# A change to a kernel

A Trainium2 kernel in Tile. Each change is traced through the code before it is run; then its result is given, and at the end why.

## The inputs

From the reference program:

~~~python
D_MODEL = 1024
BATCH = 1
SEQ = 512
DEPTH = 1
GLA_HEADS = 4
GLA_DK = 128
GLA_DV = 256
GLA_GATE_RANK = 16
GLA_GATE_NORM = 16.0
GLA_CHUNK = 64
SWA_HEADS = 16
SWA_KV_HEADS = 4
SWA_HEAD_DIM = 64
SWA_WINDOW = 128
SWA_BLOCK = 128
ROPE_THETA = 500000.0
ROPE_DIM = SWA_HEAD_DIM // 4
PEER_HEADS = 8
PEER_NKEYS = 128
PEER_EXPERTS = PEER_NKEYS * PEER_NKEYS
PEER_QDIM = 256
PEER_TOPK = 16
PEER_TOKEN_BLOCK = 128
NORM_EPS = 1e-6
GLA_KW = GLA_HEADS * GLA_DK
GLA_VW = GLA_HEADS * GLA_DV
SWA_QW = SWA_HEADS * SWA_HEAD_DIM
SWA_KVW = SWA_KV_HEADS * SWA_HEAD_DIM
IN_SPLITS = (GLA_KW, GLA_KW, GLA_VW, GLA_VW, GLA_GATE_RANK, SWA_QW, SWA_KVW, SWA_KVW, D_MODEL, D_MODEL)
IN_WIDTH = sum(IN_SPLITS)
IN_SPLIT_POINTS = tuple(int(v) for v in np.cumsum(IN_SPLITS)[:-1])
kernel_name = 'hybrid_gla_swa_sink_peer'
_drawn_inputs = setup_inputs
def setup_inputs(seed: int = 0) -> dict:
    key = jax.random.key(seed)
    ks = jax.random.split(key, 17)
    f32 = jnp.float32
    nrm = lambda k, shape, scale: jax.random.normal(k, shape, f32) * scale
    return {
        'x': nrm(ks[0], (BATCH, SEQ, D_MODEL), 1.0),
        'norm_mix_g': 1.0 + nrm(ks[1], (DEPTH, D_MODEL), 0.02),
        'w_in': nrm(ks[2], (DEPTH, D_MODEL, IN_WIDTH), D_MODEL ** -0.5),
        'w_gk2': nrm(ks[3], (DEPTH, GLA_GATE_RANK, GLA_KW), GLA_GATE_RANK ** -0.5),
        'b_gk': nrm(ks[4], (DEPTH, GLA_KW), 0.1),
        'gla_norm_g': 1.0 + nrm(ks[5], (DEPTH, GLA_DV), 0.02),
        'q_norm_g': 1.0 + nrm(ks[6], (DEPTH, SWA_HEAD_DIM), 0.02),
        'k_norm_g': 1.0 + nrm(ks[7], (DEPTH, SWA_HEAD_DIM), 0.02),
        'attn_sinks': nrm(ks[8], (DEPTH, SWA_HEADS), 0.1),
        'w_branch_a': nrm(ks[9], (DEPTH, GLA_VW, D_MODEL), GLA_VW ** -0.5),
        'w_branch_b': nrm(ks[10], (DEPTH, SWA_QW, D_MODEL), SWA_QW ** -0.5),
        'w_out': nrm(ks[11], (DEPTH, D_MODEL, D_MODEL), D_MODEL ** -0.5),
        'norm_ffn_g': 1.0 + nrm(ks[12], (DEPTH, D_MODEL), 0.02),
        'w_peer_q': nrm(ks[13], (DEPTH, D_MODEL, PEER_HEADS * PEER_QDIM), D_MODEL ** -0.5),
        'peer_sub_keys': nrm(ks[14], (DEPTH, PEER_HEADS, 2, PEER_NKEYS, PEER_QDIM // 2), (PEER_QDIM // 2) ** -0.5),
        'peer_u': nrm(ks[15], (DEPTH, PEER_EXPERTS, D_MODEL), D_MODEL ** -0.5),
        'peer_v': nrm(ks[16], (DEPTH, PEER_EXPERTS, D_MODEL), D_MODEL ** -0.5),
    }
def setup_inputs(seed=0):
    import zlib
    import numpy as np
    out = dict(_drawn_inputs(seed))
    spreads = {}
    factors = {'norm_mix_g': 3.965,
     'b_gk': 4.169,
     'gla_norm_g': 8.0,
     'q_norm_g': 8.0,
     'k_norm_g': 8.0,
     'attn_sinks': 8.0,
     'norm_ffn_g': 8.0,
     'w_peer_q': 3.943,
     'peer_sub_keys': 3.952,
     'peer_u': 4.374,
     'peer_v': 3.92}
    for name, (base, spread) in spreads.items():
        noise = np.random.default_rng([zlib.crc32(name.encode()), seed]).standard_normal(out[name].shape)
        drawn = base * np.exp(spread * noise) if base else spread * noise
        out[name] = __import__('jax').numpy.asarray(drawn.astype(out[name].dtype))
    for name, factor in factors.items():
        out[name] = (out[name] * factor).astype(out[name].dtype)
    return out
~~~

## The kernel

This version passes the check below. Parts that the changes do not touch are left out, as marked.

~~~python
from contextlib import ExitStack
import numpy as np
import concourse.bass as bass
import concourse.tile as tile
from concourse import mybir
from concourse._compat import with_exitstack
F32 = mybir.dt.float32
F32R = mybir.dt.float32r
BF = mybir.dt.bfloat16
I32 = mybir.dt.int32
U32 = mybir.dt.uint32
AF = mybir.ActivationFunctionType
OP = mybir.AluOpType
AX = mybir.AxisListType
PSUM = bass.MemoryType.PSUM
DRAM = bass.MemoryType.DRAM
D = 1024
T = 512
NT = 4
KB = 8
EPS = 1e-6
NEG = -1e30
SM = dict(gmix=(0, 8), gffn=(8, 16), glag=(16, 18), bgk=(18, 22), qg=(22, 86), kg=(86, 150),
          sink=(150, 166), cos=(166, 198), sin=(198, 230))
NSM = 230
WB = (2, 3)
NGA = 6
NXU = 6
XNB = {0: (0, 1, 2, 3), 1: (4, 5), 2: (6, 7)}
RS = (2, 2, 3, 4, 5, 5, 5, 6, 6, 7, 8, 9, 9, 9, 11, 11, 11, 11, 12, 12, 12, 14, 14, 14, 15, 16)
DVELO = 20
NWARM = 11
POOLLO = 6
DS = (1, 3, 5, 7, 9, 11, 13, 16)
LO = ((0, 2, 16, 0), (2, 2, 8, 32), (4, 4, 4, 48), (8, 8, 1, 64))
GH = [[f"gk{h}", f"gq{h}", f"gv{h}", f"gv{h}"] for h in range(4)]
UNITS = (["skv"] * 4 + ["glr"] + ["sq"] * 8 + ["gr"] * 8 + ["gb"] * 8
         + GH[0] + GH[1] + ["wb"] * WB[0] + GH[2] + ["wb"] * (WB[1] - WB[0]) + GH[3] + ["wb"] * (8 - WB[1])
         + ["ga"] * NGA + ["wa", "ga"] * (8 - NGA) + ["wa"] * NGA + ["wo"] * 8 + ["wpq"] * 16)
NB = 128
N0 = 88
NRP = 10
NOO = 4
AHEAD = 3
LEAD = 17
TAIL = 5
SLACK = 3.0
DUTY = 0.97
LAND = 14.0
POOLQ = 9.0
GL = 6
HD = (3, 2, 2, 3, 2, 2, 2, 0, 0)
XG = 24
XR = 128 // XG
XS = -(-128 // XR)
XP_ = XG * XR
TG = 128 + XG
TB = 128 - XG
TD = T - TG
CT, CL = 32, 8
NGR = (TD - 128) // 4
NCT = (TD - 128 - CL) // CT
GA, GB = NCT * 4 * CT, (1 + 128 // CL) * 4 * CL
GO = GA + 4 * CL
assert NCT * CT + CL == TD - 128
CQ = CT // 4
PIECES = [(0, GA, 0, NCT * CT, CT), (GA, GA + GB, NCT * CT, TD, CL)] if CL < CT else [(0, GA + GB, 0, TD, CT)]
PHASES = [(0, N0), (N0, N0 + 20), (N0 + 20, NB)]
KEEP = N0 // 2 - NRP
VORD = [[*range(2 * KEEP, N0), *range(2 * KEEP)] if lo == 0 else [*range(lo, hi)] for lo, hi in PHASES]
QORD = [b // 4 for o in VORD for b in o[::4]]
DENSE = [(kind, b) for (lo, hi), o in zip(PHASES, VORD) for kind in "UV" for b in (range(lo, hi) if kind == "U" else o)]
assert KEEP % 2 == 0 and N0 % 4 == 0
@with_exitstack
def tile_block(ctx, tc, xT, wst, smalls, wgk2, keysT, uT, vv, uv_rows, out):
    nc = tc.nc
    ctx.enter_context(tc.manual_schedule())
    P = ctx.enter_context(tc.tile_pool(name="keep", bufs=1, side="left"))
    PS = ctx.enter_context(tc.tile_pool(name="psum", bufs=1, space=PSUM))
    sF = ctx.enter_context(ExitStack())
    F = sF.enter_context(tc.tile_pool(name="front", bufs=1, side="right"))
    xt = F.tile([128, KB, T], F32, name="xt", tag="gr")
    sm = P.tile([128, NSM], F32, name="sm")
    nc.sync.dma_start(sm, smalls)
    def S(n):
        return sm[:, SM[n][0]:SM[n][1]]
    ones = F.tile([128, 128], F32, name="ones")
    nc.vector.memset(ones, 1.0)
    eps = P.tile([128, 1], F32, name="eps")
    nc.vector.memset(eps, EPS)
    jp = F.tile([128, 128], I32, name="jp")
    nc.gpsimd.iota(jp, pattern=[[1, 128]], base=0, channel_multiplier=-1)
    ident = P.tile([128, 128], F32, name="ident")
    nc.vector.tensor_scalar(ident, jp, 0.0, None, op0=OP.is_equal)
    DR = ctx.enter_context(tc.tile_pool(name="scratch", bufs=1, space=DRAM))
    g3 = DR.tile([NB // 4 * 128 * 512, 1], F32, name="g3")
    zero = F.tile([128, 128], F32, name="zero")
    nc.gpsimd.memset(zero, 0.0)
    zq = [0]
    def zero_fill():
        if zq[0] < 16:
            nc.sync.dma_start(g3.rearrange("(n p a b) c -> n p a (b c)", n=16, p=128, b=128)[zq[0]],
                              zero[:, None, :].to_broadcast([128, 8, 128]))
            zq[0] += 1
    class Stream:
        def __init__(self, nraw, nsp, ahead):
            self.src, self.raw, self.hi, self.sp = [], {}, {}, {}
            self.nraw, self.nsp, self.ahead = nraw, nsp, ahead
            self.nd = self.nh = self.ns = 0
            self.lo_eng = lambda u: nc.gpsimd
            self.defer, self.goal, self.more = False, 0, 0
        def tile(self, tag, dt, u, n):
            k = u - len(UNITS)
            if k >= 0 and k % (n + 1) == n:
                return Dn.tile([128, 1024], dt, name=f"{tag}{u}", tag=tag + "x", bufs=1)
            return P.tile([128, 1024], dt, name=f"{tag}{u}", tag=tag, bufs=n)
        def dmas(self, n):
            while self.nd < min(n, len(self.src)):
                r = self.tile("raw", F32, self.nd, self.nraw)
                if self.nd:
                    nc.sync.dma_start(r, self.src[self.nd])
                self.raw[self.nd] = r
                self.nd += 1
        def first(self, u, j):
            if j == 0:
                self.hi[u] = self.tile("whi", F32R, u, self.nsp)
                self.sp[u] = (self.hi[u], P.tile([128, 1024], F32R, name=f"wlo{u}", tag="wlo", bufs=self.nsp))
                self.nh = self.ns = u + 1
            hi, lo = [x[:, j * 512:(j + 1) * 512] for x in self.sp[u]]
            r = self.raw[u][:, j * 512:(j + 1) * 512]
            nc.scalar.copy(hi, r)
            nc.vector.tensor_tensor(lo, r, hi.bitcast(F32), OP.subtract)
        def his(self, n):
            while self.nh < min(n, len(self.src)):
                u = self.nh
                self.dmas(u + 1)
                hi = self.tile("whi", F32R, u, self.nsp)
                nc.scalar.copy(hi, self.raw[u])
                self.hi[u] = hi
                self.nh += 1
        def splits(self, n):
            while self.ns < min(n, len(self.src)):
                u = self.ns
                self.his(u + 1)
                r, hi = self.raw.pop(u), self.hi.pop(u)
                lo = P.tile([128, 1024], F32R, name=f"wlo{u}", tag="wlo", bufs=self.nsp)
                self.lo_eng(u).tensor_tensor(lo, r, hi.bitcast(F32), OP.subtract)
                self.sp[u] = (hi, lo)
                self.ns += 1
        def get(self, u):
            self.dmas(u + self.nraw + 1)
            self.goal = u + 1 + self.ahead
            self.splits(u + 1 if self.defer else self.goal)
            if self.more:
                self.his(self.goal + self.more)
            self.dmas(u + self.nraw + self.more + 1)
            return self.sp.pop(u)
    st = Stream(3, 3, 2)
    for i in range(len(UNITS)):
        st.src.append(wst[i])
    if uT is not None:
        for kind, b in DENSE:
            st.src.append(uT[b] if kind == "U" else vv[b])
# ... lines 164 to 172 left out
    warm = PS.tile([128, 128], F32, name="warm", tag="S2")
# ... lines 174 to 176 left out
    def unit(name):
        assert UNITS[pos[0]] == name, (UNITS[pos[0]], name, pos[0])
        pos[0] += 1
        return st.get(pos[0] - 1)
    mi, nm = [0], [4]
    def mbank(shape=None, dt=F32):
        mi[0] += 1
        return PS.tile(shape or [128, 512], dt, name=f"mm{mi[0]}", tag=f"M{mi[0] % nm[0]}")
    ones_acc = {}
    def split(hi_ap, lo_ap, src, lo_eng=None, hi_eng=None):
        (hi_eng or nc.scalar.copy)(hi_ap, src)
        (lo_eng or nc.gpsimd).tensor_tensor(lo_ap, src, hi_ap.bitcast(F32), OP.subtract)
    def proj(w, act, n=T, c0=0, bank=None, each=None):
        whi, wlo = w
        ahi, alo = act
        ps = bank if bank is not None else mbank()
        whi = whi.rearrange("p (k c) -> p k c", k=KB)
        wlo = wlo.rearrange("p (k c) -> p k c", k=KB)
        for kb in range(KB):
            for i, (a, b) in enumerate(((whi, ahi), (whi, alo), (wlo, ahi))):
                nc.tensor.matmul(ps[:, :n], a[:, kb, :], b[:, kb, c0:c0 + n],
                                 start=(kb == 0 and i == 0), stop=(kb == KB - 1 and i == 2))
            if each is not None:
                each()
        return ps
    def tproj(w, act, banks, kb0, kk, N, first, last, each=None):
# ... lines 203 to 205 left out
        for k in range(kk):
            kb = kb0 + k
            for t in range(NT):
                if each is not None:
                    each()
                for i, (a, b) in enumerate(((ahi, whi), (alo, whi), (ahi, wlo))):
                    nc.tensor.matmul(banks[t], a[:, kb, t * 128:(t + 1) * 128], b[:, k, :],
                                     start=(first and k == 0 and i == 0),
                                     stop=(last and k == kk - 1 and i == 2))
    def tables(n):
        nc.scalar.preload_act_table_set(n)
    def newton(r, src, sc, m):
        nc.vector.tensor_scalar(m, src, sc, EPS, OP.mult, OP.add)
        nc.vector.tensor_tensor(m, m, r, OP.mult)
        nc.vector.tensor_tensor(m, m, r, OP.mult)
        nc.vector.tensor_scalar(m, m, -0.5, 1.5, OP.mult, OP.add)
        nc.vector.tensor_tensor(r, r, m, OP.mult)
    LNEXP = "natural_log_exp_and_others"
    hhi = P.tile([128, KB, T], F32R, name="hhi", tag="hhi")
    hlo = P.tile([128, KB, T], F32R, name="hlo", tag="hlo")
    sW = ctx.enter_context(ExitStack())
    W = sW.enter_context(tc.tile_pool(name="swa", bufs=1, side="left"))
    Bt = F.tile([128, 4, T], F32, name="Bt", tag="Bt")
# ... lines 229 to 239 left out
    rb = F.tile([128, T], F32, name="rb", tag="rb")
    rt = F.tile([128, 4, NT], F32, name="rt")[:, 0:2]
    def x_norm():
        for kb in range(KB):
            s = W.tile([128, T], F32, name="xsq", tag="t2", bufs=6)
# ... lines 245 to 252 left out
        ssq = PS.tile([128, 512], F32, name="ssq", tag="O")
        sst = PS.tile([128, 512], F32, name="sst", tag="PT")
# ... lines 255 to 262 left out
    H = (hhi, hlo)
    mcur = W.tile([128, 128], U32, name="mcur")
    nc.vector.tensor_scalar(mcur, jp, 0.0, None, op0=OP.is_le)
    mprev = W.tile([128, 128], U32, name="mprev")
    nc.vector.tensor_scalar(mprev, jp, 0.0, None, op0=OP.is_gt)
    fcur = W.tile([128, 128], F32, name="fcur")
    nc.vector.tensor_scalar(fcur, jp, 0.0, None, op0=OP.is_ge)
    fprev = W.tile([128, 128], F32, name="fprev")
    nc.vector.tensor_scalar(fprev, jp, 0.0, None, op0=OP.is_lt)
    mbd = F.tile([128, 128], U32, name="mbd")
    nc.vector.tensor_scalar(mbd, jp, 0.0, None, op0=OP.is_ge)
    nc.vector.memset(mbd[0:64, 64:128], 0)
    qg8 = W.tile([128, 64], F32, name="qg8")
    nc.vector.tensor_scalar(qg8, S("qg"), 0.125, None, op0=OP.mult)
    kgq = W.tile([128, 64], F32, name="kgq")
    nc.vector.tensor_copy(kgq[:, 0:16], S("kg")[:, 0:16])
    nc.vector.tensor_tensor(kgq[:, 16:], S("kg")[:, 16:], qg8[:, 16:], OP.mult)
    nsink = W.tile([128, 16], F32, name="nsink")
# ... lines 281 to 283 left out
    qrot = W.tile([128, 4, NT, 8], F32, name="qrot")
# ... lines 285 to 287 left out
    sq = F.tile([128, NT, 1024], F32, name="sqraw", tag="gb")
    sk = W.tile([128, NT, 256], F32, name="skraw")
    sv = W.tile([128, NT, 256], F32, name="sv")
    qT = F.tile([128, KB, T], F32, name="qT", tag="A16")
    kT = W.tile([128, 2, T], F32, name="kT")
    def heads_norm(raw, nt, t, g):
        nh = 8 // nt
        s = W.tile([128, T], F32, name="hsq", tag="t2", bufs=6)
        r3 = raw.rearrange("p t (h d) -> p (t h) d", d=64)
        r4 = raw.rearrange("p t (h d) -> p t h d", d=64)
        nc.scalar.activation(s.rearrange("p (t x) -> p t x", t=nt), raw, AF.Square)
        ss = W.tile([128, 8], F32, name="hss", tag="hss", bufs=4)
        nc.vector.tensor_reduce(ss, s.rearrange("p (h d) -> p h d", d=64), AX.X, OP.add)
        s1 = W.tile([128, 2, 8], F32, name="hsr", tag="hsr", bufs=4)
# ... lines 302 to 306 left out
        nc.vector.tensor_tensor(r3, r3, g[:, None, :].to_broadcast([128, 8, 64]), OP.mult)
        rotate(r4, [x[:, t:t + nt] for x in (cos, sin, cos, sin)], nt, nh)
    def rotate(r4, tabs, nt, nh):
        x1, x2 = r4[:, :, :, 0:8], r4[:, :, :, 8:16]
        tm = [W.tile([128, NT, 8, 8], F32, name=f"rp{i}", tag="rp", bufs=4)[:, 0:nt, 0:nh] for i in range(4)]
        for i, x in enumerate((x1, x2, x2, x1)):
            nc.vector.tensor_tensor(tm[i], x, tabs[i][:, :, None, :].to_broadcast([128, nt, nh, 8]), OP.mult)
        nc.vector.tensor_tensor(x1, tm[0], tm[1], OP.subtract)
        nc.vector.tensor_tensor(x2, tm[2], tm[3], OP.add)
    def transpose_to(dst, srcs, tag):
        p = PS.tile([128, 512], F32, name="tp", tag=tag)
        for i, s in enumerate(srcs):
            nc.tensor.transpose(p[:, i * 128:(i + 1) * 128], s, ident)
        nc.scalar.copy(dst, p[:, :len(srcs) * 128].rearrange("p (a b) -> p a b", b=128))
    def q_prep(c):
        def tr(t):
            transpose_to(qT[:, 4 * c:4 * c + 4, t * 128:(t + 1) * 128],
                         [sq[:, t, (4 * c + i) * 128:(4 * c + i + 1) * 128] for i in range(4)], "PT" if t % 2 else "O")
        raw = sq[:, :, c * 512:(c + 1) * 512]
        r4 = raw.rearrange("p t (h d) -> p t h d", d=64)
        ss = W.tile([128, NT, 8], F32, name="qss", tag="qss", bufs=3)
        rr = W.tile([128, NT * 8], F32, name="qsr", tag="qss", bufs=3)
        m_ = W.tile([128, NT * 8], F32, name="qsm", tag="qss", bufs=3)
        for t in range(NT):
            s = W.tile([128, T], F32, name="hsq", tag="t2", bufs=6)
# ... lines 332 to 340 left out
        for t in range(0, NT, 2):
            nc.vector.tensor_tensor(r4[:, t:t + 2], r4[:, t:t + 2], rr[:, 8 * t:8 * t + 16].rearrange(
                "p (t h) -> p t h", h=8)[:, :, :, None].to_broadcast([128, 2, 8, 64]), OP.mult)
        yield 4
        rotate(r4, [qrot[:, i] for i in range(4)], NT, 8)
        yield 9
        for t in range(NT):
# ... lines 348 to 351 left out
        def tr(t):
            transpose_to(kT[:, :, t * 128:(t + 1) * 128],
                         [sk[:, t, i * 128:(i + 1) * 128] for i in range(2)], "PT" if t % 2 else "O")
# ... lines 355 to 364 left out
    obh = F.tile([128, KB, T], F32R, name="obh", tag="obh")
    obl = F.tile([128, KB, T], F32R, name="obl", tag="obl")
    F.tile([128, 8], F32, name="fpad")
    def fillers():
        while fill:
            fill.pop(0)()
        st.splits(st.goal)
        st.dmas(st.goal + st.nraw - st.ahead)
    def swa():
        st_ = {}
        def a(i):
            t, kvb, hf = i // 4, (i // 2) % 2, i % 2
            sp = PS.tile([128, 2, 2, 256], F32, name="sp", tag="S2")
# ... lines 378 to 387 left out
            m = W.tile([128, 4, 128], F32, name="sm_", tag="t2", bufs=6)
# ... lines 389 to 397 left out
            stt = W.tile([128, 5, 4], F32, name="stt", tag="stt", bufs=4)
# ... lines 399 to 402 left out
            p = W.tile([128, 4, 128], F32, name="p_", tag="t2", bufs=6)
# ... lines 404 to 410 left out
        def b(i):
            t = i // 4
            p = st_[i]
            pt = PS.tile([128, 4, 128], F32, name="pt", tag="PT")
            for j in range(4):
                nc.tensor.transpose(pt[:, j], p[:, j], ident)
            pc = W.tile([128, 4, 128], F32, name="pc", tag="pc", bufs=2)
            nc.vector.tensor_tensor(pc, pt, fcur[:, None, :].to_broadcast([128, 4, 128]), OP.mult)
            pp = None
            if t:
                pp = W.tile([128, 4, 128], F32, name="pp", tag="pp", bufs=2)
                nc.vector.tensor_tensor(pp, pt, fprev[:, None, :].to_broadcast([128, 4, 128]), OP.mult)
            st_[i] = (pc, pp)
        def c(i):
            t, kvb, hf = i // 4, (i // 2) % 2, i % 2
            pc, pp = st_.pop(i)
            o = PS.tile([128, 2, 128], F32, name="o_", tag="M3" if i % 2 else "O")
            for q, pr in enumerate((pc, pp)[:1 + min(t, 1)]):
                for ab in range(2):
                    kv = kvb * 2 + ab
                    nc.tensor.matmul(o[64 * ab:64 * ab + 64], sv[:, t - q, kv * 64:kv * 64 + 64],
                                     pr[:, 2 * ab:2 * ab + 2, :], start=q == 0, stop=q == min(t, 1))
            return o
        def d(i, o):
            t, kvb, hf = i // 4, (i // 2) % 2, i % 2
            bs = slice(kvb * 4 + hf * 2, kvb * 4 + hf * 2 + 2)
            ts = slice(t * 128, t * 128 + 128)
            split(obh[:, bs, ts], obl[:, bs, ts], o, lo_eng=nc.vector)
# ... lines 439 to 454 left out
    def step(n=1):
        for _ in range(n):
            while side:
                try:
                    next(side[0])
                    break
                except StopIteration:
                    side.pop(0)
    def flush():
        while side:
            step()
    wait = [0]
    def tick():
        wait[0] -= 1
        while wait[0] <= 0 and side:
            try:
                wait[0] += next(side[0]) or 4
            except StopIteration:
                side.pop(0)
        wait[0] = max(wait[0], 0)
    side.append(x_norm())
    def evac(dst, src, t, dve=None):
        if t % 2 if dve is None else dve:
            nc.vector.tensor_scalar(dst, src, rt[:, 0, t:t + 1], None, op0=OP.mult)
        else:
            nc.scalar.activation(dst, src, AF.Copy, scale=rt[:, 0, t:t + 1])
# ... lines 481 to 489 left out
    ps = proj(w, H, bank=PS.tile([128, 2, 512], F32, name="glrp", tag="S2")[:, 0], each=tick)
    glr = W.tile([16, T], F32, name="glr")
    nc.scalar.copy(glr, ps[0:16, :])
    nc.vector.tensor_tensor(glr, glr, rb[0:16, :], OP.mult)
    wg2 = W.tile([16, T], F32, name="wg2")
    nc.sync.dma_start(wg2, wgk2)
    zm = W.tile([128, T], F32, name="zm")
    nc.gpsimd.memset(zm, 1.0)
    nc.gpsimd.memset(zm.rearrange("p (c s) -> p c s", s=64)[:, :, 0:1], 0.0)
    def decay():
        for h in range(4):
            z = PS.tile([128, T], F32, name="z", tag="PT" if h % 2 else "O")
            nc.tensor.matmul(z, wg2[:, h * 128:(h + 1) * 128], glr, start=True, stop=True)
            az = W.tile([128, T], F32, name="az", tag="t2", bufs=6)
# ... lines 504 to 506 left out
            mz = W.tile([128, T], F32, name="mz", tag="t2", bufs=6)
# ... lines 508 to 520 left out
    gr = F.tile([128, KB, T], F32, name="gr", tag="gr")
    NR = 3
    late, fill = [], []
    def gr_act(d):
        fill.append(lambda: nc.scalar.activation(gb[:, d], gr[:, d], AF.Tanh, scale=0.5))
        late.append(d)
    def gr_late():
        while fill:
            fill.pop(0)()
        while late:
            d = late.pop(0)
            nc.vector.scalar_tensor_tensor(gr[:, d], gb[:, d], 1.0, gr[:, d], OP.add, OP.mult)
    for d in range(8):
        w = unit("gr")
        if d == NR:
            flush()
            gb = F.tile([128, KB, T], F32, name="gb", tag="gb")
# ... lines 538 to 562 left out
    G = sG.enter_context(tc.tile_pool(name="gla", bufs=1, side="right"))
    oT = F.tile([128, 8, T], F32, name="oT", tag="A16")
    am = []
    for i in range(2):
        a_ = G.tile([128, NT, 128], F32, name=f"am{i}")
# ... lines 568 to 570 left out
    def rr_step(n=1):
        for _ in range(n):
            if side:
                g = side.pop(0)
                try:
                    next(g)
                    side.append(g)
                except StopIteration:
                    pass
    def mid():
        n = [0]
        def f():
            n[0] += 1
            if n[0] == 4:
                rr_step(1)
        return f
    def gla_units(h):
        for n in ("gk", "gq"):
            w = unit(f"{n}{h}")
            ps = proj(w, H)
            t_ = G.tile([128, T], F32, name=f"{n}{h}", tag=n, bufs=2)
# ... lines 592 to 595 left out
        v = G.tile([128, NT, 256], F32, name=f"v{h}", tag="v", bufs=2)
# ... lines 597 to 604 left out
    SC = 128 ** -0.5
    def gla(h):
        B = Bt[:, h]
# ... lines 608 to 610 left out
        qt = G.tile([128, T], F32, name="qt", tag="qt", bufs=1)
        kt = G.tile([128, T], F32, name="kt", tag="kt", bufs=1)
        tmp = lambda: G.tile([128, T], F32, name="gt", tag="gt", bufs=3)
# ... lines 614 to 625 left out
        dd = G.tile([128, 8], F32, name="dd", tag="dd", bufs=2)
# ... lines 627 to 631 left out
        dt = G.tile([128, NT], F32, name="dt", tag="dt", bufs=2)
# ... lines 633 to 635 left out
        a = PS.tile([128, 2, NT, 128], F32, name="att", tag="S2")
# ... lines 637 to 642 left out
        A = am[h % 2]
# ... lines 644 to 650 left out
        kp = PS.tile([128, 3, 128], F32, name="kp", tag="PT")
        for t in range(3):
            nc.tensor.transpose(kp[:, t], k[:, t * 128:t * 128 + 128], ident)
        ke = G.tile([128, 3, 128], F32, name="ke", tag="ke", bufs=1)
        nc.scalar.copy(ke, kp)
        yield
        s = PS.tile([128, 4, 256], F32, name="st", tag="S2")
# ... lines 658 to 660 left out
        for t in range(3):
            n = G.tile([128, 256], F32, name="state", tag="state", bufs=3)
# ... lines 663 to 668 left out
        for eb in range(2):
            es = slice(eb * 128, eb * 128 + 128)
            o = PS.tile([128, T], F32, name="og", tag="PT" if eb else "O")
# ... lines 672 to 679 left out
        for eb in range(2):
            s_ = G.tile([128, T], F32, name="gsq", tag="gt", bufs=3)
# ... lines 682 to 685 left out
        ss = PS.tile([128, T], F32, name="gss", tag="PT" if h % 2 else "O")
        nc.tensor.matmul(ss, ones, sqs[0], start=True, stop=True)
        tables(LNEXP)
        r = G.tile([128, T], F32, name="grr", tag="gr_", bufs=1)
        nc.scalar.activation(r, ss, AF.Ln, bias=eps, scale=1.0 / 256)
        nc.scalar.activation(r, r, AF.Exp, scale=-0.5)
        newton(r, ss, 1.0 / 256, G.tile([128, T], F32, name="gl", tag="gt", bufs=3))
# ... lines 693 to 696 left out
    def wb_units(ds):
        for d in ds:
            w = unit("wb")
            ps = proj(w, (obh, obl), each=mid())
            nc.vector.scalar_tensor_tensor(gb[:, d], gb[:, d], 1.0, ps, OP.add, OP.mult)
            yield
# ... lines 703 to 721 left out
    gat = F.tile([128, 4, T], F32, name="gat", tag="Bt")
    def ga_unit(d):
        w = unit("ga")
        ps = proj(w, H, each=mid())
        gas[d] = gat[:, d] if d < 4 else gr[:, d - 4]
        nc.vector.tensor_tensor(gas[d], ps, rb, OP.mult)
    def ga_act(d):
        nc.scalar.activation(gas[d], gas[d], AF.Tanh, scale=0.5)
    oah = F.tile([128, KB, T], F32R, name="oah", tag="obh")
    oal = F.tile([128, KB, T], F32R, name="oal", tag="obl")
    def oa_split(d):
        nc.vector.scalar_tensor_tensor(oT[:, d], gr[:, d], 0.5, oT[:, d], OP.mult, OP.mult)
        split(oah[:, d], oal[:, d], oT[:, d], lo_eng=(nc.vector if d % 2 else nc.gpsimd))
# ... lines 735 to 747 left out
    M = sM.enter_context(tc.tile_pool(name="merge", bufs=1, side="right"))
    mh = P.tile([128, KB, T], F32R, name="mh", tag="hhi")
    ml = P.tile([128, KB, T], F32R, name="ml", tag="hlo")
    mrs = {}
    def wa_unit(d):
        w = unit("wa")
        ps = proj(w, (oah, oal))
        r = M.tile([128, T], F32, name="mr", tag="mr", bufs=8)
        nc.vector.scalar_tensor_tensor(r, gas.pop(d), 1.0, ps, OP.add, OP.mult)
        nc.vector.tensor_tensor(r, r, gb[:, d], OP.add)
        mrs[d] = r
# ... lines 759 to 767 left out
    x2 = F.tile([128, KB, T], F32, name="xt2", tag="gr")
    nc.sync.dma_start(x2, xT)
    sM.close()
    bt4 = F.tile([128, 4, T], F32, name="bt4", tag="Bt")
    x1 = F.tile([128, KB, T], F32, name="x1T", tag="A16")
    XP = ctx.enter_context(tc.tile_pool(name="xtok", bufs=1, side="left"))
    ssq = PS.tile([128, 512], F32, name="ssq2", tag="S2")
    xtok = XP.tile([128, D], F32, name="xtok")
    xtk2 = XP.tile([128, D], F32, name="xtk2", tag="xtk2")
    misc = XP.tile([128, 512], F32, name="misc")
    w3 = XP.tile([128, 128], F32, name="w3")
    x2d = DR.tile([XP_, D], F32, name="x2d")
    x1s = DR.tile([128, NT, D], F32, name="x1s")
    x1t = F.tile([128, NT, D], F32, name="x1t", tag="gb")
    sR = ctx.enter_context(ExitStack())
    RA = sR.enter_context(tc.tile_pool(name="work", bufs=1, side="left"))
    def slot(dt=F32, name="oo", n=1024):
        return RA.tile([128, n], dt, name=name, tag="oo", bufs=NOO)
# ... lines 786 to 789 left out
    xuh = F.tile([128, KB, T], F32R, name="xuh", tag="obh")
    xul = F.tile([128, KB, T], F32R, name="xul", tag="obl")
    def x1_tail(d):
        if d >= 6:
            nc.tensor.matmul(ssq, ones, sqs.pop(d), start=(d == 6), stop=(d == 7))
        p = PS.tile([128, NT, 128], F32, name="tp", tag="PT" if d % 2 else "O")
        for t in range(NT):
            nc.tensor.transpose(p[:, t], x1[:, d, t * 128:(t + 1) * 128], ident)
        return p
# ... lines 799 to 815 left out
    xh = P.tile([128, KB, T], F32R, name="xh", tag="hhi")
    xl = P.tile([128, KB, T], F32R, name="xl", tag="hlo")
    tables(LNEXP)
    rb = F.tile([128, T], F32, name="rb2", tag="rb")
# ... lines 820 to 824 left out
    xn0 = F.tile([128, KB, 256], F32, name="xn0", tag="gr")
    XN, XU = (xh, xl), (xuh, xul)
    qpt = [xtk2[:, 0:T], xtk2[:, T:], misc[:, 0:T]]
    hr, qps = {}, {}
    def xn_hi(kb):
        h = bt4[:, kb % 4]
        nc.vector.scalar_tensor_tensor(h, x1[:, kb], S("gffn")[:, kb:kb + 1], rb, OP.mult, OP.mult)
        nc.scalar.copy(xh[:, kb], h)
        hr[kb] = h
    def xn_lo(kb):
        (nc.gpsimd if kb > 3 else nc.vector).tensor_tensor(xl[:, kb], hr[kb], xh[:, kb].bitcast(F32), OP.subtract)
        h = hr.pop(kb)
        nc.scalar.copy(xn0[:, kb, 0:128], h[:, 0:128])
        nc.scalar.copy(xn0[:, kb, 128:128 + XP_].rearrange("p (r t) -> p r t", t=XG),
                       h[:, None, 128:TG].to_broadcast([128, XR, XG]))
    def xtok_fill(dst, c, n, hf):
        p = mbank()
        for i in range(4):
            nc.tensor.transpose(p[0:n, i * 128:(i + 1) * 128], xn0[:, hf * 4 + i, c:c + n], ident)
        nc.scalar.copy(dst[0:n, hf * 512:(hf + 1) * 512], p[0:n, :])
    gate = RA.tile([128, NT, 8, 16], F32, name="gate")
# ... lines 846 to 852 left out
    def top16(jobs):
        for v, ix, src, tmp in jobs:
            nc.vector.max(v[:, 0:8], src)
        for v, ix, src, tmp in jobs:
            nc.vector.max_index(ix[:, 0:8], v[:, 0:8], src)
        for v, ix, src, tmp in jobs:
            nc.vector.match_replace(tmp, v[:, 0:8], src, NEG)
        for v, ix, src, tmp in jobs:
            nc.vector.max(v[:, 8:16], tmp)
        for v, ix, src, tmp in jobs:
            nc.vector.max_index(ix[:, 8:16], v[:, 8:16], tmp)
    nm[0] = 2
    def scores(hp):
        qp = qps.pop(hp)
        sc = PS.tile([128, NT, 128], F32, name="sc", tag=("PT", "O", "M2", "M3")[hp % 4])
# ... lines 868 to 879 left out
    def cands(h):
        top16([(best[:, t, h], posu[:, t, h], cdt[h % 2][:, t], c2t[t]) for t in range(NT)])
    for hp in range(17):
# ... lines 883 to 895 left out
        if hp == 1:
# ... lines 897 to 899 left out
            rtk = RA.tile([128, NT], F32, name="rtk")
            nc.scalar.copy(rtk, ps[:, 0:NT])
        if hp % 2 and hp >= 3:
            cands((hp - 3) // 2)
        if hp == NXU - 1:
# ... lines 905 to 908 left out
            Dn = ctx.enter_context(tc.tile_pool(name="dense", bufs=1, side="right"))
            R = sR.enter_context(tc.tile_pool(name="route", bufs=1, side="left"))
            idf = R.tile([128, NT, 2, 16, 8], BF, name="idf")
            idd = R.tile([128, NT, 16, 8], BF, name="idd")
            iof = R.tile([128, 128], F32, name="iof")
            nc.gpsimd.iota(iof, pattern=[[1, 128]], base=0, channel_multiplier=0, allow_small_or_imprecise_dtypes=True)
            qb = Dn.tile([128, 4096], F32, name="qb", tag="gbuf", bufs=2)
# ... lines 916 to 919 left out
        if hp == 9:
            c16 = R.tile([128, 16, 8], BF, name="c16")
            clo = R.tile([128, 16, 8], BF, name="clo")
# ... lines 923 to 927 left out
    gd = DR.tile([NB // 4, 128, GO], F32, name="gd")
    hs = DR.tile([KEEP, 128, 2 * TD], F32, name="hs")
    eidx, eid2 = [misc[:, a:b].bitcast(I32) for a, b in ((0, 128), (384, 384 + XS))]
    wgt, hd, wgt2, hd2 = [misc[:, a:b] for a, b in ((128, 256), (256, 384), (384 + XS, 384 + 2 * XS),
                                                    (384 + 2 * XS, 384 + 3 * XS))]
    def tree(dst, m):
        for n in (1, 2, 4):
            nc.vector.tensor_tensor(m[:, 0::2 * n], m[:, 0::2 * n], m[:, n::2 * n], OP.add)
            if n < 4:
                yield
        nc.vector.tensor_tensor(dst, m[:, 0], m[:, 8], OP.add)
    pb = R.tile([128, 2, NT, 128], BF, name="pb")
    pbf = pb.rearrange("p s t x -> p s (t x)")
    def kh(v):
        return v.rearrange("p (t k h) -> p t k h", t=NT, h=8)
    def positions():
        pf = posu.rearrange("p t h k -> p (t h k)")
        sl = [slot(dt, "pt_") for dt in (F32, F32, U32)]
        i3, i1, q, q2, m = sl[0][:, 0:512], sl[0][:, 512:], sl[1][:, 0:512], sl[1][:, 512:], sl[2][:, 0:512]
        nc.vector.tensor_scalar(i3, pf, 64.0, 0.75, OP.is_ge, OP.mult)
        nc.vector.tensor_scalar(i1, pf, 32.0, None, OP.is_ge)
        nc.vector.scalar_tensor_tensor(q, pf, 48.0, i3, OP.is_ge, OP.add)
        yield
        nc.vector.scalar_tensor_tensor(q2, q, 0.5, i1, OP.mult, OP.add)
        nc.vector.tensor_scalar(m, q2, -8.0, 15.0, OP.mult, OP.add)
        nc.vector.tensor_tensor(m, m, pf, OP.bitwise_and)
        nc.vector.tensor_copy(kh(pbf[:, 1]), m.rearrange("p (t h k) -> p t k h", t=NT, h=8))
    def eq_mult(t, sd):
        eq = R.tile([128, 16, 128], BF, name="eq", tag="eq", bufs=1)
        e4 = eq.rearrange("p a (k h) -> p a k h", h=8)
        pk = pb[:, sd, t].rearrange("p (k h) -> p k h", h=8)
        nc.vector.tensor_tensor(e4, pk[:, None].to_broadcast([128, 16, 16, 8]),
                                (c16 if sd else clo)[:, :, None, :].to_broadcast([128, 16, 16, 8]),
                                OP.is_equal if sd else OP.is_ge)
        ix = idf[:, t, 1] if sd else idd[:, t]
        nc.vector.tensor_tensor(e4, e4, ix[:, :, None, :].to_broadcast([128, 16, 16, 8]), OP.mult)
        return eq
    def decode(t):
        ij = R.tile([128, 2, 128], F32, name="ij", tag="ij", bufs=2)
# ... lines 967 to 979 left out
        eg = R.tile([128, 2, 128], F32, name="eg", tag="eg")
        gk = eg[:, 1]
        nc.vector.tensor_copy(gk.rearrange("p (k h) -> p k h", h=8), gf)
        if t == 1:
            nc.vector.scalar_tensor_tensor(eg[:, 0].bitcast(I32), ij[:, 0], 128.0, ij[:, 1], OP.mult, OP.add)
            def copy(r):
                n = min(XS, 128 - r * XS)
                nc.sync.dma_start(misc[r * XG:(r + 1) * XG, 384:384 + 2 * XS].rearrange("p (s k) -> p s k", s=2)[:, :, 0:n],
                                  eg[0:XG, :, r * XS:r * XS + n])
            gout.extend([lambda r=r: copy(r) for r in range(XR)])
        yield
        p = PS.tile([128, 3, 128], F32, name="ijp", tag="PT")
        for i, s_ in enumerate((ij[:, 0], ij[:, 1], gk)):
            nc.tensor.transpose(p[:, i], s_, ident)
        ijg = R.tile([128, 3, 128], F32, name="ijg", tag="ijg", bufs=2)
        nc.scalar.copy(ijg, p)
        ijgs[t] = ijg
    addr = XP.tile([128, 128], I32, name="addr")
    scs, heads = [], [[] for _ in range(8)]
    def place(ij):
        r4 = R.tile([128, 128], I32, name="r4")
        tk = R.tile([128, 4], I32, name="tk")
        nc.gpsimd.iota(tk[:, 0:1], pattern=[[0, 1]], base=0, channel_multiplier=1)
        nc.vector.tensor_scalar(tk[:, 1:2], tk[:, 0:1], 128 - CL, None, OP.bitwise_and)
        tf = R.tile([128, 4], F32, name="tf")
        nc.vector.tensor_copy(tf[:, 0:2], tk[:, 0:2])
        nc.vector.scalar_tensor_tensor(tf[:, 2:3], tf[:, 1:2], 3.0, tf[:, 0:1], OP.mult, OP.add)
        nc.vector.tensor_copy(r4, ij[:, 0])
        nc.vector.tensor_scalar(r4, r4, 3, None, OP.bitwise_and)
        a = ij[:, 1]
        nc.vector.scalar_tensor_tensor(a, ij[:, 0], 32.0, a, OP.mult, OP.add)
        nc.vector.tensor_scalar(a, a, 512.0, tf[:, 2:3], OP.mult, OP.add)
        f = R.tile([128, 128], F32, name="pf")
        nc.vector.tensor_copy(f, r4)
        nc.vector.scalar_tensor_tensor(addr, f, CL - 16384.0, a, OP.mult, OP.add)
    def scatter(h, k):
        c = k * 8 + h
        nc.gpsimd.nop()
        i = nc.gpsimd.indirect_dma_start(
            out=g3, out_offset=bass.IndirectOffsetOnAxis(ap=addr[:, c:c + 1], axis=0), in_=w3[:, c:c + 1],
            in_offset=None, compute_op=OP.add).ins
        tc.declare_no_dep(i, group=f"head{h}", reason="a token's experts differ within a head")
        tc.add_to_no_dep_group(f"head{h}", i)
        heads[h].append(i)
        if h and k == 0:
            after(i, h - 1)
        pool[0] += 2.3
        xfer(0.33)
    def after(i, h):
        for o in heads[h]:
            tc.add_manual_dep(i, o.name, mybir.DependencyInfo(mybir.DependencyClass.Sync, mybir.DependencyReason.DATA),
                              reason="the same place can be another head's")
# ... lines 1032 to 1034 left out
    def xfer(us):
        dma[0] += us / DUTY
    def onehot(n):
        t, t0 = divmod(TG + 4 * n, 128)
        ijg = ijgs[t]
        o = slot(F32, "oh").rearrange("p (s k x) -> p s k x", s=2, k=4)
        nc.vector.tensor_tensor(o[:, 0], iof[:, None, :].to_broadcast([128, 4, 128]),
                                ijg[:, 1, t0:t0 + 4][:, :, None].to_broadcast([128, 4, 128]), OP.is_equal)
        for k in range(4):
            nc.vector.tensor_scalar(o[:, 1, k], iof, ijg[:, 0, t0 + k:t0 + k + 1], ijg[:, 2, t0 + k:t0 + k + 1],
                                    OP.is_equal, OP.mult)
        hot[n] = o
    def gmm(n):
# ... lines 1048 to 1050 left out
        if q == 0:
            gbs[c] = Dn.tile([128, 128, CT if c < NCT else CL], F32, name="gbuild", tag="gbuf", bufs=2)
        o = hot.pop(n)
        p = PS.tile([128, 4, 128], F32, name="gp", tag=("M2", "M3", "O")[n % 3])
# ... lines 1055 to 1057 left out
        if q == CQ - 1 or n == NGR - 1:
            g = gbs.pop(c).rearrange("p (q i) t -> p q (i t)", i=4)
            o0, o1 = c * 4 * CT, min((c + 1) * 4 * CT, GO)
            def put(x):
                nc.sync.dma_start(gd[x:x + 4, :, o0:o1].rearrange("q j x -> j q x"), g[:, x:x + 4])
                xfer(0.9)
            gout.extend([lambda x=x: put(x) for x in range(0, 32, 4)])
    def route():
# ... lines 1066 to 1074 left out
        mx = R.tile([128, 32], F32, name="gmax")
# ... lines 1076 to 1092 left out
        ss = R.tile([128, 32], F32, name="gsum")
# ... lines 1094 to 1121 left out
        for i in range(NGR):
            t = (TG + 4 * i) // 128 + 1
            k = i - (128 * (t - 1) - TG) // 4 if t > 2 else i
            if t < NT - 1 and k in DS:
                if k == DS[0]:
                    dec = decode(t)
# ... lines 1128 to 1134 left out
            yield
    late, early, used, acc2 = [False], [0], [-1], []
    held, more = [False], []
    nxt, born, end, en = [], {}, [False], [0]
    sel = XP.tile([128, XG], F32, name="sel")
    nc.gpsimd.tensor_tensor(sel, ident[:, 0:XG], ident[:, XG:2 * XG], OP.add)
# ... lines 1141 to 1144 left out
    def gates():
        for h, w in pend:
            nc.scalar.activation(h, h, AF.Gelu)
            nc.scalar.activation(h, h, AF.Copy, scale=w)
        pend.clear()
    def gather():
        slots = [("v", s_) for s_ in range(128)] + [("y", s_) for s_ in range(XS)]
        n_ = len(slots)
        use = {"v": (128, hd, wgt, eidx), "y": (XP_, hd2, wgt2, eid2)}
        xs_ = {"v": xtok}
        acc = {"v": XP.tile([128, D], F32, name="accv", tag="xtk2")}
        nc.sync.dma_start(acc["v"], x1s[:, 0])
        rows, grp, n = {}, None, 0
        def issue(k):
            nonlocal grp, n
            while not held[0] and n < min(n_, k + (3 if late[0] else 2) + 2 * end[0]):
                for i in range(min(2 if late[0] else 1, n_ - n)):
                    if late[0]:
                        if i == 0:
                            pool_, tag, k_ = (P, "hlo", 1) if end[0] and en[0] % 3 == 0 else (Dn, "gbuf", 2)
                            en[0] += end[0]
                            grp = pool_.tile([128, 2, 2 * D], F32, name="rows", tag=tag, bufs=k_)
                        rows[n] = grp[:, i]
                    else:
                        rows[n] = R.tile([128, 2 * D], F32, name="row", tag="er", bufs=2)
                        early[0] = n + 1
                    ix = use[slots[n][0]][3]
                    nc.gpsimd.indirect_dma_start(
                        out=rows[n], out_offset=None, in_=uv_rows,
                        in_offset=bass.IndirectOffsetOnAxis(ap=ix[:, slots[n][1]:slots[n][1] + 1], axis=0))
                    n += 1
                    pool[0] += 1.5
                    born[n - 1] = max(pe[0], pool[0])
                    xfer(2.54)
        def product(k):
            if k == 112:
                xs_["y"] = Lt.tile([128, D], F32, name="xtk3")
                nc.sync.dma_start(xs_["y"][0:XP_, :], x2d)
            kind, s_ = slots[k]
            m, h_, w_, _ = use[kind]
            cur, hc = rows[k][0:m, 0:D], h_[0:m, s_:s_ + 1]
            nc.vector.scalar_tensor_tensor(cur, cur, 1.0, xs_[kind][0:m, :], OP.mult, OP.mult, accum_out=hc)
            pend.append((hc, w_[0:m, s_:s_ + 1]))
            if late[0]:
                gates()
            dve[0] += 1.22
            used[0] = k
        def addition(k):
            gates()
            kind, s_ = slots[k]
            m, h_, w_, _ = use[kind]
            cur = rows.pop(k)[0:m, D:]
            if kind == "y" and s_ == 0:
                acc["y"] = Lt.tile([128, D], F32, name="accy")
                nc.vector.tensor_scalar(acc["y"][0:m, :], cur, h_[0:m, 0:1], None, op0=OP.mult)
            else:
                a_ = acc[kind][0:m, :]
                nc.vector.scalar_tensor_tensor(a_, cur, h_[0:m, s_:s_ + 1], a_, OP.mult, OP.add)
            if kind == "v" and s_ == 127:
                nc.sync.dma_start(out[0:128, :], acc["v"])
            dve[0] += 1.31
# ... lines 1206 to 1212 left out
        yield
        while pv < n_:
            if pu < n_ and pu - pv < (2 if end[0] else 1):
                product(pu)
                pu += 1
            else:
                addition(pv)
                pv += 1
            nxt[:] = [pu] if pu == pv < n_ else []
            yield
        acc2.append(acc["y"])
    ring, gts, wrs, ws, accs = {}, {}, {}, {}, {}
    later, two = [], [None]
    def get(kind, b):
        assert DENSE[pos[0] - base] == (kind, b)
        pos[0] += 1
        xfer(1.27)
        return st.get(pos[0] - 1)
    def h_step(b, each=None):
        w = get("U", b)
        if LEAD <= b < N0 and b % 2 == 0:
            if b % 4 == 0 or two[0] is None:
                two[0] = PS.tile([128, 2, 512], F32, name="hp2", tag="S2")
            bank = two[0][:, b % 4 // 2]
        else:
            bank = PS.tile([128, 512], F32, name="hp", tag=f"M{(b // 2 if LEAD <= b < N0 else b) % 2}")
# ... lines 1239 to 1241 left out
        if b % 2 == 0:
            if spill:
                ring[p] = Dn.tile([128, 2, TD], F32, name="hw", tag="hw", bufs=2)
                Dn.tile([128, 8], F32, name="dpad", tag="dpad", bufs=1)
            else:
                ring[p] = Dn.tile([128, 2, TD], F32, name="ring", tag="ring", bufs=NRP)
        gates()
        nc.scalar.activation(ring[p][:, b % 2], ps[:, :TD], AF.Gelu)
        pe[0] += 24 * (TD / 2400 + 0.014)
        if spill and b % 2:
            nc.scalar.dma_start(hs[p], ring.pop(p).rearrange("p i t -> p (i t)"))
            xfer(0.9)
# ... lines 1254 to 1256 left out
    def h_load(p):
        if p < KEEP:
            ring[p] = Dn.tile([128, 2, TD], F32, name="ring", tag="ring", bufs=NRP)
            nc.sync.dma_start(ring[p].rearrange("p i t -> p (i t)"), hs[p])
            xfer(0.9)
    def g_load(n, eng=nc.sync):
        q = QORD[n]
        g = Lt.tile([128, GA + GB], F32, name="gt", tag="gt", bufs=2)
        eng.dma_start(g[:, 0:GO], gd[q])
        i = eng.dma_start(g[:, GO:], g3.rearrange("(q p x) c -> q p (x c)", p=128, x=512)[q]).ins
        if n == 0:
            assert not scs
            after(i, 7)
        xfer(1.8)
        gts[q] = g
    def w_a(p):
        c0 = p % 2 * 2
        g, h = gts[p // 2], ring.pop(p)
        wr = Lt.tile([128, 2, TD], F32, name="wr", tag="wr", bufs=2)
        for x0, x1, t0, t1, ct in PIECES:
            nc.vector.tensor_tensor(wr[:, :, t0:t1].rearrange("p i (c t) -> p i c t", t=ct),
                                    h[:, :, t0:t1].rearrange("p i (c t) -> p i c t", t=ct),
                                    g[:, x0:x1].rearrange("p (c i t) -> p i c t", i=4, t=ct)[:, c0:c0 + 2], OP.mult)
        dve[0] += (4 * TD + 150 + 150 * len(PIECES)) / 960
        hi = Lt.tile([128, 2, TD], F32R, name="wh", tag="wh", bufs=3)
        nc.scalar.copy(hi, wr)
        wrs[p] = (wr, hi)
    def w_b(p):
        wr, hi = wrs.pop(p)
        lo = Lt.tile([128, 2, TD], F32R, name="wl", tag="wl", bufs=2)
        nc.vector.tensor_tensor(lo, wr, hi.bitcast(F32), OP.subtract)
        for i in range(2):
            ws[2 * p + i] = (hi[:, i], lo[:, i])
    def v_mm(c, b, w, first, last):
        vh_, vl_ = w
        hi, lo = ws[b]
        cs = slice(c * 128, (c + 1) * 128)
        for i, (v_, a) in enumerate(((vh_, hi), (vh_, lo), (vl_, hi))):
            nc.tensor.matmul(accs[c][:, 0:TD], v_[:, cs], a, start=(first and i == 0), stop=(last and i == 2))
    def v_step(b, first, last):
        w = get("V", b)
        for c in range(8) if first else range(7, -1, -1):
            v_mm(c, b, w, first, last)
        ws.pop(b)
        pe[0] += 24 * (TD / 2400 + 0.014)
    base = len(UNITS)
    def lo_eng(u):
        if u - base < POOLLO:
            return nc.gpsimd
        dve[0] += 1.142
        return nc.vector
# ... lines 1308 to 1311 left out
    def feed():
        due[0] += per[0]
        while due[0] >= 1:
            due[0] -= 1
            if next(r_, 0) == 0:
                per[0] = 0.5
                if gout:
                    gout.pop(0)()
    def pump():
        for x in (dve, dma, pool):
            x[0] = max(x[0], pe[0] - SLACK)
        for _ in range(2):
            if side and (early[0] or not held[0]) and max(dve[0], dma[0], pool[0] - (0 if late[0] else POOLQ)) < pe[0] + SLACK:
                if nxt and not late[0] and pe[0] < born[nxt[0]] + LAND:
                    break
                u = used[0]
                step()
                if used[0] > u:
                    break
    def sum_phase(ph):
        def add(c, src):
            nc.vector.tensor_tensor(yT[:, c], yT[:, c], src, OP.add)
            dve[0] += 0.47
        if ph:
            ev = Lt.tile([128, 2, TD], F32, name="ev", tag="wr", bufs=2)
# ... lines 1337 to 1345 left out
    def finish(c):
        z = yT[:, c]
        nc.vector.tensor_tensor(z, z, accs[c][:, 0:TD], OP.add)
        def tr():
            p = PS.tile([128, 4, 128], F32, name="yt", tag=BANKS[c])
# ... lines 1351 to 1363 left out
    BANKS = ("S2", "S2", "PT", "O", "M2", "M3", "M1", "M0")
    b_s = NB
    for ph, (b0, b1) in enumerate(PHASES):
        vo = VORD[ph]
        for b in range(b0, b1):
# ... lines 1369 to 1380 left out
            if b == N0 - TAIL - 6:
                late[0] = held[0] = True
            if b == N0 - TAIL - 1:
                while early[0]:
                    step()
                sR.close()
                Lt = ctx.enter_context(tc.tile_pool(name="late", bufs=1, side="right"))
                yT = Lt.tile([128, 8, TD], F32, name="yT")
            if b == N0 - GL:
                assert next(r_, 0) == 0
                while gout:
                    gout.pop(0)()
                g_load(0, nc.gpsimd)
                g_load(1, nc.gpsimd)
                held[0] = False
                more[0]()
            pool[0] = max(pool[0], pe[0] - SLACK)
            if scs:
                b_s = min(b_s, b)
                k = HD[(b - b_s) % len(HD)]
                for x in scs[:k]:
                    scatter(*x)
                del scs[:k]
            if b >= RS[-1]:
                pump()
        while later:
            later.pop(0)()
        big = PS.tile([128, 2, 512], F32, name="oacc", tag="S2")
        for c, tg in enumerate(BANKS):
            accs[c] = big[:, c] if c < 2 else PS.tile([128, 512], F32, name="oa", tag=tg)
        last = b1 == NB
        end[0] = last
        for k in range(len(vo) - 2 if last else len(vo)):
            b = vo[k]
            if not ph and 2 <= k <= 2 * KEEP and k % 2 == 0:
                h_load(k // 2 - 1)
            if k % 4 == 1 and (b0 + k) // 4 + 2 < NB // 4:
                g_load((b0 + k) // 4 + 2)
            if k % 2 and k + 3 < len(vo):
                w_a(vo[k + 3] // 2)
            pump()
            if k % 2 == 0 and k + 2 < len(vo):
                w_b(vo[k + 2] // 2)
            v_step(b, k == 0, k == len(vo) - 1)
            if k == len(vo) - 1 and not last:
                sum_phase(ph)
            pump()
            if b == NB - 6:
                xr = P.tile([128, 4, D], F32, name="xr", tag="hhi")
# ... lines 1430 to 1444 left out
    for hf in range(2):
        ch = slice(hf * 512, (hf + 1) * 512)
        ps = PS.tile([128, 512], F32, name="xo", tag=f"M{1 - hf}")
# ... lines 1448 to 1450 left out
def layout(inputs):
    f = np.float32
    A = {k: np.asarray(v) for k, v in inputs.items()}
# ... lines 1454 to 1463 left out
    def ws(w):
        n = w.shape[1] // 128
        return w.reshape(8, 128, n, 128).transpose(2, 1, 0, 3).reshape(n, 128, 1024)
    def tm(w, kk):
        n = w.shape[1]
        return w.reshape(8 // kk, kk, 128, n).transpose(0, 2, 1, 3).reshape(8 // kk, 128, kk * n)
# ... lines 1470 to 1484 left out
    row = lambda v: np.broadcast_to(v, (128, v.size))
# ... lines 1486 to 1490 left out
    U, V = A["peer_u"][0], A["peer_v"][0]
    C = np.ascontiguousarray
# ... lines 1493 to 1502 left out
def kernel(**inputs):
# ... lines 1504 to 1507 left out
    for name, a in layout(inputs).items():
        arrays[f"in_{name}_dram"] = a
        args.append(nc.dram_tensor(f"in_{name}_dram", a.shape, mybir.dt.from_np(a.dtype), kind="ExternalInput").ap())
    args.append(nc.dram_tensor("out_0_dram", (T, D), F32, kind="ExternalOutput").ap())
# ... lines 1512 to 1516 left out
~~~

## The check

Each version is built for the chip and then run in the instruction-level simulator with its race detector on. The run must end, and the outputs must be finite and agree with the reference within bounds. A version can fail by a data race, a semaphore race, a deadlock, NaN or inf, wrong values, a read of memory that it has not written, or a refusal by the build. The simulator fills memory that was never written with NaN and refuses most reads of bytes that still belong to an earlier tile. Tile gives a tile its slot at its first write; tiles of one tag take their slots in the order in which the code first writes them, while other ready work may be reordered; a deadlock over slots is found when the kernel is built.

## Change 1, to the kernel above

~~~diff
--- before.py
+++ after.py
@@ -39,7 +39,7 @@
          + ["ga"] * NGA + ["wa", "ga"] * (8 - NGA) + ["wa"] * NGA + ["wo"] * 8 + ["wpq"] * 16)
 NB = 128
 N0 = 88
-NRP = 10
+NRP = 8
 NOO = 4
 AHEAD = 3
 LEAD = 17
@@ -997,7 +997,8 @@
     addr = XP.tile([128, 128], I32, name="addr")
     scs, heads = [], [[] for _ in range(8)]
     def place(ij):
-        r4 = R.tile([128, 128], I32, name="r4")
+        pg = R.tile([128, 2, 128], F32, name="eg", tag="eg")
+        f, r4 = pg[:, 0], pg[:, 1].bitcast(I32)
         tk = R.tile([128, 4], I32, name="tk")
         nc.gpsimd.iota(tk[:, 0:1], pattern=[[0, 1]], base=0, channel_multiplier=1)
         nc.vector.tensor_scalar(tk[:, 1:2], tk[:, 0:1], 128 - CL, None, OP.bitwise_and)
@@ -1009,7 +1010,6 @@
         a = ij[:, 1]
         nc.vector.scalar_tensor_tensor(a, ij[:, 0], 32.0, a, OP.mult, OP.add)
         nc.vector.tensor_scalar(a, a, 512.0, tf[:, 2:3], OP.mult, OP.add)
-        f = R.tile([128, 128], F32, name="pf")
         nc.vector.tensor_copy(f, r4)
         nc.vector.scalar_tensor_tensor(addr, f, CL - 16384.0, a, OP.mult, OP.add)
     def scatter(h, k):
@@ -1157,7 +1157,7 @@
         rows, grp, n = {}, None, 0
         def issue(k):
             nonlocal grp, n
-            while not held[0] and n < min(n_, k + (3 if late[0] else 2) + 2 * end[0]):
+            while not held[0] and n < min(n_, k + 3 + 2 * end[0]):
                 for i in range(min(2 if late[0] else 1, n_ - n)):
                     if late[0]:
                         if i == 0:
@@ -1166,7 +1166,7 @@
                             grp = pool_.tile([128, 2, 2 * D], F32, name="rows", tag=tag, bufs=k_)
                         rows[n] = grp[:, i]
                     else:
-                        rows[n] = R.tile([128, 2 * D], F32, name="row", tag="er", bufs=2)
+                        rows[n] = R.tile([128, 2 * D], F32, name="row", tag="er", bufs=3)
                         early[0] = n + 1
                     ix = use[slots[n][0]][3]
                     nc.gpsimd.indirect_dma_start(
~~~

### Trace

1. Diff hunks in order.
 - `NRP = 8` alters the tag "ring" (`bufs=NRP`), `KEEP`, `hs`, `VORD`, `QORD`, and through them the `DENSE` order.
 - `place` takes `f` and `r4` as two halves of a new tile of tag "eg" in pool `R`; the tiles "r4" and "pf" go.
 - `issue` uses a window of 3 while `late[0]` is False as well.
 - Tag "er" goes from 2 to 3 buffers of 2*1024*4 = 8192 B.

2. Constants. KEEP = 44-8 = 36. The assert holds: 36 is even, and 88 % 4 is 0. XG = 24 gives TG = 152 and TD = 360. `VORD[0]` is 72..87, then 0..71. `QORD` begins 18, 19, 20, 21, 0. Both are derived from KEEP, and `hs` is shaped [36, ...], so indices agree.

3. Does the phase 0 ring refill still work? Unspilled pairs 36..43 are 8 tiles for 8 slots. `w_a(vo[k + 3] // 2)` runs at odd k. Pair 36+j stands at position 2j, so it is consumed at k = 2j-3, the first two before the loop. `h_load(p)` runs at k = 2p+2. For p = 0 it takes pair 36's slot, and `w_b(vo[2] // 2)` at k = 0 already needs pair 37 weighted. For p = 8 (k = 18), it takes the slot of `h_load(0)`, consumed at k = 13. For p = 35 (k = 72), it takes the slot of p = 27, consumed at 13+54 = 67. Each release precedes its reuse, so phase 0 closes.

4. Does phase 1 fit? `PHASES` is unchanged: `(N0, N0 + 20)` is blocks 88..107, ten pairs 44..53, and the last phase is 108..127, also ten. The stage `for b in range(b0, b1)` runs every U step before the V loop. Each even b not spilled does `ring[p] = Dn.tile(... tag="ring", bufs=NRP)`; `hs` has only 36 pairs, so pairs from 44 up have no place there. Formerly there were ten tiles for ten slots; now ten for eight.

5. Who frees a slot? Only `ring.pop(p)` in `w_a` ends the reading of an unspilled ring tile in the printed lines. Pair 52's first write is the Gelu at b = 104 and needs pair 44's tile free; pair 53's at b = 106 needs pair 45's. The printed V loop starts `w_a` at k = 1 with `vo[4]`, pair 46. Pairs 44 and 45 are therefore weighted by an omitted call before the loop. Lines 1369 to 1380, 1254 to 1256 and `sum_phase` are left out, so its exact block is not shown.

6. What if that call comes after block 104? ACT holds `nc.scalar.activation(ring[p][:, b % 2], ...)` until `w_a(44)` on DVE. ScalarE and VectorE queues are strict FIFO in the Trainium skill's PSUM page, and the kernel uses `manual_schedule`. Later `his` copies on ACT stand behind that Gelu. DVE's `addition` steps, traced by `pump`, need `gates()` activations that can stand behind that Gelu too, and such a step can stand before `w_a(44)`. Each queue then waits on the other: a cycle. A `w_a(44)` ahead of b = 104 and a `w_a(45)` ahead of b = 106 would break it. Gates for q = 22 are loaded at phase 0's k = 81, so data alone would allow that, while nothing printed places it there.

7. "eg" in `place`: r4 is written by `tensor_copy(r4, ij[:, 0])`, masked, then copied to the other half `f`; the halves do not overlap and dtypes match the old ones. Against neighbours: `decode` at t == 1 queues deferred copies reading `eg[0:XG, ...]`. Whether `place` is called before that eg or amid another decode is in omitted lines of `decode` and `route`; this stays open and unguessed.

8. "er" with 3 buffers: in `issue`, n < k+3 allows rows k, k+1, k+2, three tiles for three slots. `addition` pops row k, after which its slot is reusable. In late mode the window was already 3. The call to `issue` is left out, but window and slots agree.

9. Space: er adds 8192 B; ring frees 2*2*360*4 = 5760 B and place frees 1024 B, a net rise of 1408 B per partition where `R` and `Dn` live together. The total cannot be formed from the printed pools, so a refusal remains possible but unproven.

10. Weighing: the ring shortage in phases 1 and 2 ranks first, since the ten pairs there are not tied to NRP and eight slots suffice only if hidden calls release two pairs early. The eg reuse and the net growth are lesser risks. The forecast is a slot deadlock found at build, with doubt left by the omitted lines.

Verdict before the run: it deadlocks (chance of passing: 32 in 100).

### Result

The version deadlocked.

~~~text
DeadlockException: Deadlock detected!
Tile ring_14320 (needed by I-14321, InstActivation from kernel.py::1249) is waiting for a slot of tag 'ring' (without tag= or offset=, a tile's tag is its name) of pool 'dense' (bufs=8); all of that tag's slots are held by ring_13682, ring_13758, ring_13840, ring_13920, ring_14000, ring_14080, ring_14160, ring_14240.
Tile raw293_14482 (needed by I-14483, InstDMACopy from kernel.py::121) is waiting for a slot of tag 'raw' of pool 'keep' (bufs=3); all of that tag's slots are held by raw289_14293, raw290_14337, raw291_14380.
Tile hp_14382 (needed by I-14383, InstMatmult from kernel.py::197) is waiting for a slot of tag 'M0' of pool 'psum' (bufs=1); all of that tag's slots are held by hp_14295.
Tile rows_14410 (needed by I-14413, InstDMACopy from kernel.py::1172) is waiting for a slot of tag 'gbuf' of pool 'dense' (bufs=2); all of that tag's slots are held by rows_14243, rows_14323.
If the tiles on a line above must be live at the same time, raise bufs= for their tag or give some of them another tag.
  line 1512, in kernel: with tile.TileContext(nc) as tc:
~~~

## Trying a fix

Steps 4 and 5 found this: `ring_14320` fits pair 52 at b = 104, and the eight holders fit pairs 44 to 51. Each later phase fits if it has no more than 2*NRP = 16 blocks. N0 = 96 with a second boundary at N0 + 16 supplies that with three phases.

~~~diff
--- before.py
+++ after.py
@@ -39,5 +39,5 @@
          + ["ga"] * NGA + ["wa", "ga"] * (8 - NGA) + ["wa"] * NGA + ["wo"] * 8 + ["wpq"] * 16)
 NB = 128
-N0 = 88
+N0 = 96
 NRP = 8
 NOO = 4
@@ -66,5 +66,5 @@
 CQ = CT // 4
 PIECES = [(0, GA, 0, NCT * CT, CT), (GA, GA + GB, NCT * CT, TD, CL)] if CL < CT else [(0, GA + GB, 0, TD, CT)]
-PHASES = [(0, N0), (N0, N0 + 20), (N0 + 20, NB)]
+PHASES = [(0, N0), (N0, N0 + 16), (N0 + 16, NB)]
 KEEP = N0 // 2 - NRP
 VORD = [[*range(2 * KEEP, N0), *range(2 * KEEP)] if lo == 0 else [*range(lo, hi)] for lo, hi in PHASES]
~~~

Phases 1 and 2 become blocks 96 to 111 and 112 to 127, eight pairs each for eight slots. KEEP becomes 40; VORD, QORD, DENSE and the DRAM tile hs follow, and the phase 0 refill keeps its spacing. SBUF totals stay as in the failing version, with the net growth of 1408 B. Left-out lines tied to the old N0, and the reuse of eg, are the remaining risks, but most printed uses of N0 are relative. Chance of passing: 69 in 100.

The patched version passed the check.

The run confirms that eight pairs in each later phase fit eight slots, and that the three-row window, the three "er" buffers and the reuse of "eg" pass together; it was not run on a chip. For the check the patch cures the fault and keeps the whole change. It spills and reloads four more pairs through `hs` than the failing version. With `NRP` at 10 the slots would again hold ten pairs, but at 5760 B more per partition, which leaves no room for the third "er" buffer; that was not run. Nor was either of the patch's two edits run alone.

## Why change 1 failed

The rule is that no more tiles of a tag may be live at once than it has slots. It comes from the code and the message. All U steps of a phase run before its V loop, and only pairs below KEEP have a place in `hs`, so, unless a pair is released before its last U step, a later phase can hold at most 2*NRP blocks. Before the change `NRP = 10` met its 20 blocks, ten slots for ten pairs.

On a chip. The build stops while the instructions are being ordered, so no program exists and nothing reaches a chip.

The trace in hindsight. The forecast was right. Steps 4 and 5 decided it, and they hold. Steps 5 to 7 rested partly on left-out lines; the result settles that no left-out call released pair 44 in time. The "eg" reuse in `place` is untouched by the repair, and the patched version passes with it. It also keeps the three-row window of step 8 and the 1408 B growth of step 9, so the refusal that step 9 held possible did not come.

To carry over. When a constant that sets `bufs` is lowered, count the tiles live at once in every phase that uses the tag, including phases whose size does not derive from that constant.
